# A change to a kernel

A Trainium2 kernel in raw Bass. Each change is traced through the code before it is run; then its result is given, and at the end why.

## The inputs

From the reference program:

~~~python
D_MODEL = 1024
BATCH = 1
SEQ = 256
DEPTH = 1
GRID_W = 64
CTX_LEN = 256
D_MIX = D_MODEL
GLA_WIDTH = D_MIX // 2
GLA_HEADS = 4
GLA_DV = GLA_WIDTH // GLA_HEADS
GLA_DK = GLA_DV // 2
GLA_QK = GLA_HEADS * GLA_DK
GATE_RANK = 16
GATE_NORMALIZER = 16.0
CHUNK = 64
CONV_WIDTH = D_MIX - GLA_WIDTH
CONV_K = 3
N_EXPERTS = 32
TOP_K = 4
D_FF = D_MODEL
SWIGLU_LIMIT = 7.0
SWIGLU_ALPHA = 1.702
MOE_BLOCK = 256
EPS = 1e-6
Q_END = GLA_QK
K_END = Q_END + GLA_QK
V_END = K_END + GLA_WIDTH
R_END = V_END + GLA_WIDTH
AF_END = R_END + GATE_RANK
AB_END = AF_END + GATE_RANK
B_END = AB_END + CONV_WIDTH
C_END = B_END + CONV_WIDTH
PROJ_WIDTH = C_END + CONV_WIDTH
PROJ_SPLITS = (Q_END, K_END, V_END, R_END, AF_END, AB_END, B_END, C_END)
kernel_name = 'hybrid_gla_shortconv_moe_dit'
_drawn_inputs = setup_inputs
def setup_inputs(seed: int = 0) -> dict:
    key = jax.random.key(seed)
    ks = jax.random.split(key, 23)
    def nrm(k, shape, scale):
        return jax.random.normal(k, shape, jnp.float32) * scale
    return {
        'x': nrm(ks[0], (BATCH, SEQ, D_MODEL), 1.0),
        'c': nrm(ks[1], (BATCH, D_MODEL), 1.0),
        'ctx': nrm(ks[2], (BATCH, CTX_LEN, D_MODEL), 1.0),
        'c_ctx': nrm(ks[3], (D_MODEL,), 1.0),
        'w_ada': nrm(ks[4], (DEPTH, D_MODEL, 6 * D_MODEL), D_MODEL ** -0.5),
        'b_ada': nrm(ks[5], (DEPTH, 6 * D_MODEL), 0.01),
        'norm1_w': 1.0 + nrm(ks[6], (DEPTH, D_MODEL), 0.02),
        'w_in': nrm(ks[7], (DEPTH, D_MODEL, PROJ_WIDTH), D_MODEL ** -0.5),
        'a_up_f': nrm(ks[8], (DEPTH, GATE_RANK, GLA_QK), GATE_RANK ** -0.5),
        'a_bias_f': nrm(ks[9], (DEPTH, GLA_QK), 0.5),
        'a_up_b': nrm(ks[10], (DEPTH, GATE_RANK, GLA_QK), GATE_RANK ** -0.5),
        'a_bias_b': nrm(ks[11], (DEPTH, GLA_QK), 0.5),
        'gla_norm_w': 1.0 + nrm(ks[12], (DEPTH, GLA_DV), 0.02),
        'conv_w': nrm(ks[13], (DEPTH, CONV_K, CONV_WIDTH), CONV_K ** -0.5),
        'w_out': nrm(ks[14], (DEPTH, D_MIX, D_MODEL), D_MIX ** -0.5),
        'norm2_w': 1.0 + nrm(ks[15], (DEPTH, D_MODEL), 0.02),
        'router_w': nrm(ks[16], (DEPTH, D_MODEL, N_EXPERTS), D_MODEL ** -0.5),
        'router_b': nrm(ks[17], (DEPTH, N_EXPERTS), 0.01),
        'w_gu': nrm(ks[18], (DEPTH, N_EXPERTS, D_MODEL, 2 * D_FF), D_MODEL ** -0.5),
        'b_gu': nrm(ks[19], (DEPTH, N_EXPERTS, 2 * D_FF), 0.01),
        'w_dn': nrm(ks[20], (DEPTH, N_EXPERTS, D_FF, D_MODEL), D_FF ** -0.5),
        'b_dn': nrm(ks[21], (DEPTH, N_EXPERTS, D_MODEL), 0.01),
        'final_norm_w': 1.0 + nrm(ks[22], (D_MODEL,), 0.02),
    }
def setup_inputs(seed=0):
    import zlib
    import numpy as np
    out = dict(_drawn_inputs(seed))
    spreads = {}
    factors = {'gla_norm_w': 10.329,
     'router_b': 11.22,
     'b_gu': 8.0,
     'b_dn': 29.017,
     'final_norm_w': 24.199,
     'norm2_w': 2.675}
    for name, (base, spread) in spreads.items():
        noise = np.random.default_rng([zlib.crc32(name.encode()), seed]).standard_normal(out[name].shape)
        drawn = base * np.exp(spread * noise) if base else spread * noise
        out[name] = jnp.asarray(drawn.astype(out[name].dtype))
    for name, factor in factors.items():
        out[name] = (out[name] * factor).astype(out[name].dtype)
    return out
~~~

## The kernel

This version passes the check below. Parts that the changes do not touch are left out, as marked.

~~~python
from contextlib import ExitStack
import concourse.bass as bass
from concourse import mybir
F32 = mybir.dt.float32
F32R = mybir.dt.float32r
BF16 = mybir.dt.bfloat16
I32 = mybir.dt.int32
U32 = mybir.dt.uint32
ALU = mybir.AluOpType
ACT = mybir.ActivationFunctionType
AX = mybir.AxisListType
P = 128
D = 1024
KC = D // P
NT = 512
SEQ = 256
GRID_W = 64
HEADS, DK, DV = 4, 64, 128
QK = HEADS * DK
GLA_W = HEADS * DV
CONV_W = D - GLA_W
RANK = 16
CH = 64
NCH = SEQ // CH
E = 32
TOPK = 4
FF = D
LIMIT, ALPHA, EPS = 7.0, 1.702, 1e-6
GATE_NORM = 16.0
# ... lines 30 to 33 left out
TOK = 64
ITEMS = E + (SEQ * TOPK - E) // TOK
GROUP = 4
GROUPS = -(-ITEMS // GROUP)
ICOLS = GROUPS * GROUP + 1
SLOTS = 6
GU, DN = 4, 2
SPLIT = 6
PIECE = SPLIT // 2
HI_BUFS = 3
WHOLE = KC - SPLIT
HEAD_TILES = ([("ada", NT * n) for n in range(5)]
# ... lines 46 to 49 left out
NHEAD = len(HEAD_TILES)
FIRST_SLOT = (-NHEAD) % SLOTS
def head_slot(t):
    return (t + FIRST_SLOT) % SLOTS
def head_nth(t):
    return sum(head_slot(u) == head_slot(t) for u in range(t))
LAST_JOB = ([f"ada{a}" for a in range(5)] + ["qk3", "v3", "r1", "c1", "x1", "b1"]
            + [f"ada{a}" for a in range(5, 10)] + ["wo01", "wo11", "ada10", "ada11"])
HEAD_USES = [sum(head_slot(t) == j for t in range(NHEAD)) for j in range(SLOTS)]
JOBS = {}
BANK_USES = [0] * 8
def add_job(name, bank):
    JOBS[name] = (bank, BANK_USES[bank])
    BANK_USES[bank] += 1
def plan_jobs():
# ... lines 65 to 67 left out
    def job(name, banks):
        n = turn.get(banks, 0)
        turn[banks] = n + 1
        add_job(name, banks[n % len(banks)])
# ... lines 72 to 75 left out
        for half in range(2):
# ... lines 77 to 94 left out
        for half in range(2):
# ... lines 96 to 110 left out
    job("ada9", (1, 0))
    for half in range(2):
        for t in range(2):
            job(f"wo{half}{t}", (4, 5, 6))
    for t in range(10, 12):
        job(f"ada{t}", (1, 0))
    for t in range(2):
        for half in range(2):
            job(f"h2T{t}{half}", (2, 3))
    job("logits", (7,))
    job("rank", (0,))
    job("turn", (1,))
    job("start", (7,))
    job("items", (2,))
    job("bias0", (3,))
    job("bias1", (4,))
def hybrid_layer(nc, x, c, ctx_tok, c_ctx, w_ada, b_ada, norm1_w, w_in, a_up_f, a_bias_f, a_up_b, a_bias_b,
                 gla_norm_w, conv_w, w_out, norm2_w, router_w, router_b, w_gu, b_gu, w_dn, b_dn,
                 final_norm_w, out):
    plan_jobs()
    with ExitStack() as stack:
        base = (nc.sbuf_base + 63) // 64 * 64
        cursor = [base]
        def at(name, shape, dt=F32, offset=None):
            n = 4
            for s in shape[1:]:
                n *= s
            if dt == BF16:
                n //= 2
            n = (n + 31) // 32 * 32
            o = cursor[0] if offset is None else offset
            if offset is None:
                cursor[0] += n
            return nc.alloc_sbuf_tensor_at(name, shape, dt, offset=o)
        ring = at("ring", [P, SLOTS, KC, NT])
        ring_lo = [at(f"ring_lo{j}", [P, KC, NT], F32R, offset=base + 4 * KC * NT * j) for j in range(SLOTS)]
        hn2_at = cursor[0]
# ... lines 148 to 152 left out
        bias_items = at("bias_items", [P, 16, ICOLS])
# ... lines 154 to 160 left out
        eps_col = at("eps_col", [P, 1])
# ... lines 162 to 165 left out
        act_st = at("act_st", [P, KC, 2 * TOK], F32R)
        parts_at = cursor[0]
        hn2_parts = at("hn2_parts", [P, 2, 3, D], BF16)
        w_hi = at("w_hi", [P, HI_BUFS, 2, PIECE, NT], F32R)
        ident_bf = at("ident_bf", [P, P], BF16)
        y_hi = at("y_hi", [P, D], F32R)
        y_lo = at("y_lo", [P, D], F32R)
        pick = at("pick", [P, 2, 2 * TOK], BF16)
        pick_w = at("pick_w", [P, 2, 2 * TOK])
        put = at("put", [P, SEQ], F32R)
        slot_w = at("slot_w", [P, 1])
        gu_b = at("gu_b", [P, 2, 4, TOK])
        gu_c = at("gu_c", [P, 2, 4, TOK])
        sig = at("sig", [P, 2, 2, TOK])
        gated = at("gated", [P, 2, 2, TOK])
        act_full = at("act_full", [P, 2, 2, TOK])
        assert cursor[0] <= nc.sbuf_usable_end, (cursor[0], nc.sbuf_usable_end)
        cursor[0] = loop_at
        hnT_at = cursor[0]
        hnT = at("hnT", [P, 2, KC, SEQ])
        st_at = cursor[0]
        assert parts_at == st_at
        states = at("states", [P, 4, NCH, DV])
        mod = at("mod", [P, 2, D])
        resid = at("resid", [P, 2, D], offset=cursor[0])
        g1_bc = at("g1_bc", [P, D])
        norm_bc = at("norm_bc", [P, D])
        bias_at = cursor[0]
        ada_bias = at("ada_bias", [P, 2, NT])
        v_at = cursor[0]
        v_rows = at("v_rows", [P, 4, GLA_W])
        k_ctx = at("k_ctx", [P, 2, QK])
        yT = at("yT", [P, KC, SEQ])
# ... lines 199 to 206 left out
        call_at = cursor[0]
# ... lines 208 to 217 left out
        sums = at("sums", [P, 16])
# ... lines 219 to 222 left out
        k_end = at("k_end", [P, 4, 2, QK], offset=hn2_at)
        ada_bias4 = at("ada_bias4", [P, 4, NT], offset=v_at)
        r_rows = at("r_rows", [P, 2, GLA_W], offset=h1_at)
        qk_rows = at("qk_rows", [P, 2, 2 * QK], offset=h1_at + 4096)
        q_dec = at("q_dec", [P, 4, SEQ], offset=la_at)
        k_inv = at("k_inv", [P, 4, SEQ], offset=la_at + 4096)
        scores = at("scores", [P, 2, HEADS, 2, CH], offset=cmix_at)
        conv_u = at("conv_u", [P, 4, SEQ], offset=hnT_at + 8192)
        conv_y = at("conv_y", [P, 4, SEQ], offset=hnT_at + 12288)
        o_rows = at("o_rows", [P, 2, GLA_W], offset=hnT_at + 8192)
        o_sq = at("o_sq", [P, 2, GLA_W], offset=hnT_at + 12288)
        keep = at("keep", [P, HEADS, 2, CH], offset=gate_at)
        scaled = at("scaled", [P, GLA_W], offset=gate_at + 2048)
        h2T = at("h2T", [P, KC, SEQ], offset=hnT_at)
        bgu_rows = at("bgu_rows", [E, 2 * FF], offset=hnT_at + 8192)
        bdn_rows = at("bdn_rows", [E, D], offset=hnT_at + 4096)
        r_w = at("r_w", [P, KC, E], offset=cmix_at)
        rt_at = cmix_at + 1024
        r_b = at("r_b", [P, E], offset=rt_at)
        logit = at("logit", [P, 2, E], offset=rt_at + 128)
        top = at("top", [P, 2, 8], offset=rt_at + 384)
        top_i = at("top_i", [P, 2, 8], U32, offset=rt_at + 448)
        top_f = at("top_f", [P, 2, TOPK], offset=rt_at + 512)
        soft = at("soft", [P, 2, TOPK], offset=rt_at + 544)
        soft_s = at("soft_s", [P, 2], offset=rt_at + 576)
        soft_r = at("soft_r", [P, 2], offset=rt_at + 608)
        w_top = at("w_top", [P, 2, TOPK], offset=rt_at + 640)
        sel = at("sel", [P, 2, E], offset=rt_at + 672)
        w_full = at("w_full", [P, 2, E], offset=rt_at + 928)
        pos = at("pos", [P, 2, E], offset=rt_at + 1184)
        e_no = at("e_no", [P, E], offset=rt_at + 1440)
# ... lines 254 to 264 left out
        routeT = at("routeT", [E, 2, SEQ], offset=call_at + 2048)
# ... lines 266 to 270 left out
        bank = [stack.enter_context(nc.psum_tensor(f"bank{b}", [P, NT], F32)) for b in range(8)]
        acc = bank[0:4]
# ... lines 273 to 275 left out
        def sem(name):
            return stack.enter_context(nc.semaphore(name))
        def sems(name, n):
            return [sem(f"{name}{i}") for i in range(n)]
        landed = sems("landed", SLOTS)
        used = sems("used", SLOTS)
# ... lines 282 to 286 left out
        l_xres, l_norm2, l_router, l_bgu, l_bdn, l_fin, stored = (
            sem(n) for n in ("load_xres", "load_norm2", "load_router", "load_bgu", "load_bdn", "load_fin", "stored"))
# ... lines 289 to 292 left out
        mod_ready = sem("mod_ready")
        sq_done, rs_sqrt, rs_done, hn_step, hn_ready = (
            sem(n) for n in ("squares", "roots", "rstd_ready", "hn_scaled", "hn_ready"))
        z_step, e_step, ln_step, la_ready = (sem(n) for n in ("z_step", "exp_step", "ln_step", "la_ready"))
        k_ready, bx, qd_ready = sem("k_end_ready"), sem("b_exp"), sem("qk_decayed")
        conv_step, yconv, st_step, sc_zero = (
            sem(n) for n in ("conv_step", "y_conv", "state_step", "scores_zeroed"))
        o_step, o_sum, o_root, r_sig, r_silu, y_ready = (
            sem(n) for n in ("o_step", "o_sum", "o_root", "r_sigmoid", "r_silu", "y_rows"))
        h1_ready, h_sq, h_root, h_step, hn2_ready = (
            sem(n) for n in ("h1_ready", "h_sq", "h_root", "h_step", "hn2_ready"))
        rt, rt_exp, rt_sel, rt_pos, rt_own, rt_T, tab_ready, it_ready = (
            sem(n) for n in ("route_step", "route_exp", "selected", "positions", "owners", "routeT_ready",
                             "table_ready", "items_ready"))
        part_a, part_r, part_b, part_c = sem("part_0"), sem("part_0_rest"), sem("part_1"), sem("part_2")
        acc_open = sem("acc_open")
        hi_done, lo_done = sem("w_hi_done"), sem("w_lo_done")
        rows_out, folded = sem("gu_rows_out"), sem("folded")
        biased, gate_c, up_c, sig_done, gated_s, actf, acth, act_ready = (
            sem(n) for n in ("gu_biased", "gate_clamped", "up_clamped", "sigmoid", "gated", "act_full",
                                  "act_hi", "act_ready"))
        scattered, turned, put_ready, slot_w_ready = (
            sem(n) for n in ("scattered", "pick_turned", "put_ready", "slot_w_ready"))
        pick_ready, pickw_ready = sem("pick_ready"), sem("pick_w_ready")
        gathered, xs_hi_s, xs_ready = sem("gathered"), sem("xs_hi_ready"), sem("xs_ready")
        yhi_s, ylo_s = sems("y_hi_ready", 2), sems("y_lo_ready", 2)
        f_step, f_sq, f_root = sem("final_step"), sem("final_sq"), sem("final_root")
        def await_bank(eng, name):
            b, n = JOBS[name]
            if n:
                eng.wait_ge(read[b], n)
            return bank[b]
        def await_job(eng, name):
            b, n = JOBS[name]
            eng.wait_ge(full[b], n + 1)
            return bank[b]
        def after_job(eng, name):
            b, n = JOBS[name]
            eng.wait_ge(full[b], n + 1)
        def filled(ins, name):
            ins.then_inc(full[JOBS[name][0]], 1)
        def was_read(ins, name):
            ins.then_inc(read[JOBS[name][0]], 1)
        def after_read(eng, name):
            b, n = JOBS[name]
            eng.wait_ge(read[b], n + 1)
        def tok(g):
            return lambda k: hnT[:, g // 2, k, (g % 2) * P:(g % 2 + 1) * P]
        block = stack.enter_context(nc.Block())
        @block.sync
        def _(sp):
            source = {"ada": w_ada[0], "in": w_in[0], "out": w_out[0]}
            sp.dma_start(c_rows[0:KC, :], c[0].rearrange("(k p) -> k p", p=P)).then_inc(l_c, 16)
            sp.dma_start(c_rows[KC:2 * KC, :], c_ctx.rearrange("(k p) -> k p", p=P)).then_inc(l_c, 16)
            for t, (what, col) in enumerate(HEAD_TILES):
                j, n = head_slot(t), head_nth(t)
                if n:
                    after_job(sp, LAST_JOB[t - SLOTS])
                sp.dma_start(ring[:, j], source[what].rearrange("(k p) n -> p k n", p=P)[:, :, col:col + NT])\
                    .then_inc(landed[j], 16)
                if t in (1, 2):
                    half, src = t - 1, (x, ctx_tok)[t - 1]
                    sp.dma_start(x_mix[half * 64:half * 64 + 64], src[0].rearrange("(m p) n -> p m n", p=64))\
                        .then_inc(l_x, 16)
            for j in range(SLOTS):
                after_job(sp, LAST_JOB[NHEAD - SLOTS + j])
                w, col = (w_gu, NT * j) if j < GU else (w_dn, NT * (j - GU))
                sp.dma_start(ring[:, j], w[0, 0].rearrange("(k p) n -> p k n", p=P)[:, :, col:col + NT])\
                    .then_inc(landed[j], 16)
            sp.wait_ge(tab_ready, 1)
            n_items = sp.value_load(table[0:1, ICOLS:ICOLS + 1], min_val=1, max_val=ITEMS)
            with sp.Fori(0, GROUPS) as g:
                with sp.If(g * GROUP + 1 < n_items):
                    with sp.Fori(0, GROUP) as r:
                        i = sp.snap(g * GROUP + r + 1)
                        with sp.If(i < n_items):
                            e = sp.value_load(table[0:1, bass.ds(i, 1)], min_val=0, max_val=E - 1)
                            for j in range(SLOTS):
                                w = w_gu if j < GU else w_dn
                                col = NT * (j if j < GU else j - GU)
                                sp.wait_ge(used[j], i + 1)
                                sp.dma_start(ring[:, j], w[0][bass.ds(e, 1)].rearrange("e (k p) n -> p (e k) n", p=P)
                                             [:, :, col:col + NT]).then_inc(landed[j], 16)
            for j in range(SLOTS):
                sp.wait_ge(used[j], n_items + 1)
            sp.dma_start(fin_n[:, :], final_norm_w.partition_broadcast(P)).then_inc(l_fin, 16)
            for t in range(2):
                sp.wait_ge(f_step, 10 + 2 * t)
                sp.dma_start(out[0, t * P:(t + 1) * P, :], fin_y[:, t, :]).then_inc(stored, 16)
            sp.wait_ge(stored, 32)
        @block.gpsimd
        def _(pool):
            def made(ins, name=None):
                step[0] += 1
                ins.then_inc(pool_step, 1)
                pool.wait_ge(pool_step, step[0])
                if name:
                    at_step[name] = step[0]
            def select(view, op, base_, pattern, mult, fill):
                return pool.affine_select(out=view, in_=view, compare_op=op, fill=fill, base=base_,
                                          pattern=pattern, channel_multiplier=mult)
# ... lines 394 to 449 left out
                    after_job(pool, "yT1")
                    pool.dma_start(bgu_rows[:, :], b_gu[0]).then_inc(l_bgu, 16)
            pool.wait_ge(ada_used, 10)
            pool.dma_start(r_w[:, :, :], router_w[0].rearrange("(k p) e -> p k e", p=P)).then_inc(l_router, 16)
            pool.dma_start(r_b[:, :], router_b[0].partition_broadcast(P)).then_inc(l_router, 16)
            exact = dict(allow_small_or_imprecise_dtypes=True)
            made(pool.iota(e_no[:, :], pattern=[[1, E]], base=0, channel_multiplier=0, **exact))
            made(pool.iota(i_no[:, :], pattern=[[1, ICOLS]], base=0, channel_multiplier=0, **exact))
            made(pool.iota(i_no64[:, :], pattern=[[TOK, ICOLS]], base=0, channel_multiplier=0, **exact))
            made(pool.iota(limits[:, :], pattern=[[TOK, 3]], base=TOK, channel_multiplier=0, **exact))
            made(pool.iota(e_col[:, :], pattern=[[0, 1]], base=0, channel_multiplier=1, **exact))
            made(pool.memset(below[:, :], 1.0))
            made(pool.memset(tri[:, :], 1.0))
            made(select(below[:, :], ALU.is_gt, 0, [[1, E]], -1, 0.0))
            made(select(tri[:, :], ALU.is_ge, 0, [[1, P]], -1, 0.0), "tables")
            after_job(pool, "logits")
            pool.dma_start(bdn_rows[:, :], b_dn[0]).then_inc(l_bdn, 16)
        @block.scalar
        def _(act):
            def copy(o, i):
                return act.activation(o, i, ACT.Copy)
            act.wait_ge(l_c, 32)
            act.activation(c_sig[:, :], c_rows[:, :], ACT.Sigmoid).then_inc(c_sigd, 1)
            act.wait_ge(l_x, 32)
            for m in range(4):
                act.activation(hnT[:, 0, 4 * (m % 2):4 * (m % 2) + 4, :], x_mix[:, m, :].rearrange("p (a b) -> p a b", a=4),
                               ACT.Square, accum_out=sums[:, m:m + 1]).then_inc(sq_done, 1)
                act.wait_ge(sq_done, m + 1)
            act.wait_ge(pool_step, at_step["ident"])
            act.activation(rstd[:, 0:4], sums[:, 0:4], ACT.Sqrt, bias=eps_col[:, 0:1], scale=1.0 / D)\
                .then_inc(rs_sqrt, 1)
            for m in range(4):
                for half in range(2):
                    ps = await_job(act, f"hnT{m}{half}")
                    src = ps[:, :].rearrange("p (k s t) -> p s k t", k=4, s=2)
                    for s in range(2):
                        ins = copy(hnT[:, s, 4 * half:4 * half + 4, m * 64:(m + 1) * 64], src[:, s])
                        if s:
                            was_read(ins, f"hnT{m}{half}")
            ps = await_job(act, "aa")
            was_read(copy(aT[:, :], ps[0:2 * RANK, :]), "aa")
            for g in range(4):
                ps = await_job(act, f"qk{g}")
                if g < 2:
                    was_read(copy(qk_rows[:, g, :], ps[:, :]), f"qk{g}")
# ... lines 495 to 499 left out
            for g in range(4):
                act.wait_ge(e_step, g + 1)
                act.activation(la[:, g, :], la[:, g, :], ACT.Ln, bias=one_col[:, 0:1]).then_inc(ln_step, 1)
            for g in range(4):
                ps = await_job(act, f"v{g}")
                was_read(copy(v_rows[:, g, :], ps[:, :]), f"v{g}")
            for g in range(4):
                ps = await_job(act, f"kp{g}")
                was_read(act.activation(k_end[:, g], ps[:, :].rearrange("p (d n) -> p d n", d=2), ACT.Exp), f"kp{g}")
            ps = await_job(act, "dec")
            was_read(act.activation(decay[:, :, :].rearrange("p d (g h) -> p d g h", g=4), ps[:, 0:32].rearrange("p (g dp h) -> p dp g h", g=4, dp=4),
                                    ACT.Exp), "dec")
            for t in range(2):
                ps = await_job(act, f"bT{t}")
                src = ps[:, :].rearrange("p (d t) -> p d t", d=4)
                if t == 0:
# ... lines 516 to 518 left out
            for t in range(2):
                ps = await_job(act, f"r{t}")
                was_read(copy(r_rows[:, t, :], ps[:, :]), f"r{t}")
            for half in range(2):
                ps = await_job(act, f"c{half}")
                was_read(copy(conv_u[:, 2 * half:2 * half + 2, :], ps[:, :].rearrange("p (f t) -> p f t", f=2)),
                         f"c{half}")
            for t in range(2):
                ps = await_job(act, f"oi{t}")
                if t == 0:
                    act.wait_ge(yconv, 2)
# ... lines 530 to 533 left out
            for t in range(2):
                act.activation(o_sq[:, t, :], r_rows[:, t, :], ACT.Sigmoid).then_inc(r_sig, 1)
            for t in range(2):
                ps = await_job(act, f"yT{t}")
                was_read(copy(yT[:, 0:4, t * P:(t + 1) * P], ps[:, :].rearrange("p (f t) -> p f t", f=4)), f"yT{t}")
            for t in range(2):
# ... lines 540 to 542 left out
            act.wait_ge(h_sq, 2)
            act.activation(rstd[:, 12:14], sums[:, 12:14], ACT.Sqrt, bias=eps_col[:, 0:1], scale=1.0 / D)\
                .then_inc(h_root, 1)
            for t in range(2):
                act.wait_ge(hn2_ready, t + 1)
                copy(hn2_parts[:, t, 0, :], hn2[:, t, :]).then_inc(part_a, 1)
                for half in range(2):
                    ps = await_job(act, f"h2T{t}{half}")
                    was_read(copy(h2T[:, 4 * half:4 * half + 4, t * P:(t + 1) * P],
                                  ps[:, :].rearrange("p (k t) -> p k t", k=4)), f"h2T{t}{half}")
            act.wait_ge(rt, 3)
            act.activation(soft[:, :, :], soft[:, :, :], ACT.Exp).then_inc(rt_exp, 1)
            for t in range(2):
                act.wait_ge(part_r, t + 1)
                copy(hn2_parts[:, t, 1, :], resid[:, t, :]).then_inc(part_b, 1)
            def biases_out(half):
                ps = await_job(act, f"bias{half}")
                was_read(copy(bias_items[:, 8 * half:8 * half + 8, :],
                              ps[:, 0:8 * ICOLS].rearrange("p (f i) -> p f i", f=8)), f"bias{half}")
            def xs_first():
                copy(xs[:, :, 0:TOK], gather_ps[:, :].rearrange("p (k m) -> p k m", k=KC)).then_inc(xs_hi_s, 1)
            def y_first(h):
                act.activation(y_hi[:, h * NT:(h + 1) * NT], mm[h][:, :], ACT.Copy, scale=slot_w[:, 0:1])\
                    .then_inc(yhi_s[h], 1)
            biases_out(0)
            act.wait_ge(gathered, 1)
            xs_first()
            biases_out(1)
            act.activation(sig[:, 0], gu_c[:, 0, 0:2, :], ACT.Sigmoid, scale=ALPHA)
            act.wait_ge(tab_ready, 1)
            n_items = act.value_load(table[0:1, ICOLS:ICOLS + 1], min_val=1, max_val=ITEMS)
            with act.Fori(0, GROUPS) as g:
                with act.If(g * GROUP < n_items):
                    with act.Fori(0, GROUP) as r:
                        i = act.snap(g * GROUP + r)
                        with act.If(i < n_items):
                            i4 = act.snap(i * GU)
                            def halve(j):
                                act.wait_ge(landed[j], 16 * (i + HEAD_USES[j] + 1))
                                b = (j - HI_BUFS) % SLOTS
                                act.wait_ge(used[b], i + (2 if j >= HI_BUFS else 1))
                                for p in range(2):
                                    k = WHOLE + p * PIECE
                                    copy(w_hi[:, j % HI_BUFS, p], ring[:, j, k:k + PIECE, :]).then_inc(hi_done, 1)
                            def rows(j):
                                act.wait_ge(used[j], i + 2)
                                copy(gu_rows[:, j * NT:(j + 1) * NT], mm[j % 2][:, :]).then_inc(rows_out, 1)
                            def sigmoid(j):
                                act.wait_ge(gate_c, i4 + j + 1)
                                act.activation(sig[:, j % 2], gu_c[:, j % 2, 0:2, :], ACT.Sigmoid, scale=ALPHA)\
                                    .then_inc(sig_done, 1)
                            halve(0)
                            act.wait_ge(used[4], i + 1)
                            act.wait_ge(slot_w_ready, i + 1)
                            y_first(0)
                            halve(1)
                            act.wait_ge(used[5], i + 1)
                            y_first(1)
                            halve(2)
# ... lines 602 to 608 left out
                            act.wait_ge(turned, i + 1)
                            copy(put[:, :], gather_ps[:, 0:SEQ]).then_inc(put_ready, 1)
                            copy(slot_w[:, :], gather_ps[:, SEQ:SEQ + 1]).then_inc(slot_w_ready, 1)
                            sigmoid(2)
                            halve(5)
# ... lines 614 to 617 left out
            for j in range(SLOTS):
                act.wait_ge(used[j], n_items + 1)
            act.wait_ge(slot_w_ready, n_items + 1)
            y_first(0)
            y_first(1)
            act.activation(rstd_f[:, 0:2], eps_col[:, 0:1].broadcast_to([P, 2]), ACT.Sqrt).then_inc(f_sq, 1)
            act.wait_ge(f_sq, 1)
            for t in range(2):
# ... lines 626 to 632 left out
        def _(dve):
            dve.wait_ge(c_sigd, 1)
            dve.tensor_tensor(c_rows[:, :], c_rows[:, :], c_sig[:, :], ALU.mult).then_inc(c_silud, 1)
            ps = await_job(dve, "cT")
            dve.tensor_copy(c_mix[:, :, :, :], ps[:, 0:2 * KC].rearrange("p (s k) -> p k s", s=2)
                            .unsqueeze(3).broadcast_to([P, KC, 2, 64])).then_inc(c_ready, 1)
            was_read(dve.tensor_copy(c_all[:, :, :], ps[:, 0:KC].unsqueeze(2).broadcast_to([P, KC, P])), "cT")
            def landed_bias(t):
                if t < 4:
                    dve.wait_ge(l_bias4, 16)
                    return ada_bias4[:, t, :]
                dve.wait_ge(l_bias[t % 2], 16 * (t // 2 - 1))
                return ada_bias[:, t % 2, :]
            def ada_add(t, dst):
                ps = await_job(dve, f"ada{t}")
                was_read(dve.tensor_tensor(dst, ps[:, :], landed_bias(t), ALU.add), f"ada{t}")
                after_read(dve, f"ada{t}")
                dve.engine_nop().then_inc(ada_used, 1)
            def ada_scale(t, dst, cols):
                ps = await_job(dve, f"ada{t}")
                was_read(dve.scalar_tensor_tensor(out=dst, in0=ps[:, :], scalar=1.0, in1=landed_bias(t),
                                                  op0=ALU.add, op1=ALU.add), f"ada{t}")
                after_read(dve, f"ada{t}")
                ins = dve.tensor_tensor(dst, dst, norm_bc[:, cols], ALU.mult)
                ins.then_inc(ada_used, 1)
# ... lines 658 to 673 left out
            def zrow(g):
                return k_end[:, g].rearrange("p d n -> p (d n)")
            dve.wait_ge(l_abias, 32)
            for g in range(4):
                ps = await_job(dve, f"z{g}")
                was_read(dve.tensor_tensor(zrow(g), ps[:, :], a_bias[:, :], ALU.add), f"z{g}")
                after_read(dve, f"z{g}")
# ... lines 681 to 694 left out
            for t in range(2):
                ps = await_job(dve, f"qkT{t}")
                after_read(dve, f"bT{t}")
                dve.wait_ge(bx, t + 1)
# ... lines 699 to 710 left out
            for half in range(2):
                ps = await_job(dve, f"x{half}")
                after_read(dve, f"c{half}")
                u = conv_u[:, 2 * half:2 * half + 2, :]
# ... lines 715 to 730 left out
            for half in range(2):
                ps = await_job(dve, f"b{half}")
                was_read(dve.tensor_tensor(yT[:, 4 + 2 * half:6 + 2 * half, :],
                                           ps[:, :].rearrange("p (f t) -> p f t", f=2),
# ... lines 735 to 769 left out
            for t in range(2):
                for odd, name in enumerate((f"sce{t}", f"sco{t}")):
                    ps = await_job(dve, name)
                    was_read(dve.copy_predicated(
                        scores[:, t, odd:HEADS:2].rearrange("p h d t -> p h (d t)"),
# ... lines 775 to 777 left out
            for t in range(2):
                after_read(dve, f"oi{t}")
                for odd, name in enumerate((f"oe{t}", f"oo{t}")):
                    ps = await_job(dve, name)
                    dst = o_rows[:, t, :].rearrange("p (h v) -> p h v", h=HEADS)[:, odd:HEADS:2, :]
                    was_read(dve.tensor_tensor(dst, ps[:, 0:2 * DV].rearrange("p (h v) -> p h v", h=2), dst, ALU.add),
# ... lines 784 to 814 left out
            for half in range(2):
                cols = slice(half * NT, (half + 1) * NT)
                for t in range(2):
                    n = 2 * half + t
                    ps = await_job(dve, f"wo{half}{t}")
                    if n:
                        dve.wait_ge(h1_ready, n)
# ... lines 822 to 833 left out
            for t in range(2):
                dve.wait_ge(part_a, t + 1)
                dve.tensor_tensor(resid[:, t, :], hn2[:, t, :], hn2_parts[:, t, 0, :], ALU.subtract)\
                    .then_inc(part_r, 1)
            dve.tensor_copy(ident_bf[:, :], ident[:, :]).then_inc(part_r, 1)
            ada_add(10, g2_bc[:, 0:NT])
            ada_add(11, g2_bc[:, NT:2 * NT])
            dve.wait_ge(l_router, 32)
            ps = await_job(dve, "logits")
            was_read(dve.tensor_tensor(logit[:, :, :], ps[:, 0:2 * E].rearrange("p (t e) -> p t e", t=2),
                                       r_b[:, :].unsqueeze(1).broadcast_to([P, 2, E]), ALU.add), "logits")
# ... lines 845 to 876 left out
            dve.tensor_reduce(w_full[:, :, :], hot_w[:, :, :, :].rearrange("p t j e -> p t e j"), AX.X, ALU.add)\
                .then_inc(rt_pos, 1)
            ps = await_job(dve, "rank")
            dve.wait_ge(rt_sel, 1)
            dve.tensor_tensor(pos[:, :, :], ps[:, 0:2 * E].rearrange("p (t e) -> p t e", t=2), sel[:, :, :], ALU.mult)\
# ... lines 882 to 886 left out
            was_read(dve.tensor_scalar(tiles_e[:, :], tiles_e[:, :], 1.0, None, ALU.add), "rank")
            ps = await_job(dve, "start")
            after_read(dve, "rank")
            dve.tensor_copy(begin_e[:, 0:1], ps[0:E, 0:1]).then_inc(rt_own, 1)
            dve.tensor_tensor(begin_e[:, 1:2], ps[0:E, 0:1], tiles_e[:, :], ALU.add).then_inc(rt_own, 1)
            dve.tensor_scalar(begin_e[:, 2:3], ps[0:E, 0:1], float(TOK), None, ALU.mult).then_inc(rt_own, 1)
            dve.tensor_copy(table[0:1, ICOLS:ICOLS + 1], ps[0:1, 1:2]).then_inc(rt_own, 1)
            dve.wait_ge(rt_own, 4)
            dve.tensor_scalar(own[:, :], i_no[0:E, :], begin_e[:, 0:1], None, ALU.is_ge).then_inc(rt_own, 1)
            dve.wait_ge(rt_own, 5)
            dve.scalar_tensor_tensor(out=own[:, :], in0=i_no[0:E, :], scalar=begin_e[:, 1:2], in1=own[:, :],
                                     op0=ALU.is_lt, op1=ALU.mult).then_inc(rt_own, 1)
            ps = await_job(dve, "turn")
            dve.tensor_scalar(routeT[:, 0, :], ps[0:E, 0:SEQ], begin_e[:, 2:3], None, ALU.add).then_inc(rt_T, 1)
            was_read(dve.tensor_copy(routeT[:, 1, :], ps[0:E, SEQ:2 * SEQ]), "turn")
            for t in range(2):
                dve.wait_ge(part_b, t + 1)
                dve.tensor_tensor(hn2_parts[:, t, 2, :], resid[:, t, :], hn2_parts[:, t, 1, :], ALU.subtract)\
                    .then_inc(part_c, 1)
            ps = await_job(dve, "items")
            dve.tensor_copy(table[0:1, 0:ICOLS], ps[0:1, 4 * ICOLS:5 * ICOLS]).then_inc(tab_ready, 1)
            dve.tensor_tensor(item_pos[:, :, :], ps[:, 0:2 * ICOLS].rearrange("p (t i) -> p t i", t=2),
                              i_no64[:, :].unsqueeze(1).broadcast_to([P, 2, ICOLS]), ALU.subtract)\
                .then_inc(it_ready, 1)
            was_read(dve.tensor_copy(item_w[:, :, :], ps[:, 2 * ICOLS:4 * ICOLS].rearrange("p (t i) -> p t i", t=2)),
                     "items")
            dve.wait_ge(it_ready, 1)
            after_read(dve, "items")
            def make_picks(i):
                for t in range(2):
                    col = item_pos[:, t, bass.ds(i, 1)]
                    dve.tensor_scalar(pick[:, t, :], slot_no[:, :, :].rearrange("p a b -> p (a b)"), col, None,
                                      ALU.is_equal).then_inc(pick_ready, 1)
                    dve.tensor_scalar(pick_w[:, t, :], slot_no[:, :, :].rearrange("p a b -> p (a b)"), col,
                                      item_w[:, t, bass.ds(i, 1)], ALU.is_equal, ALU.mult).then_inc(pickw_ready, 1)
            dve.memset(gu_c[:, 0], 0.0)
            dve.memset(slot_w[:, :], 0.0).then_inc(slot_w_ready, 1)
            dve.memset(put[:, :].bitcast(F32), 0.0).then_inc(put_ready, 1)
            make_picks(0)
            def xs_second():
                dve.tensor_tensor(xs[:, :, TOK:2 * TOK], gather_ps[:, :].rearrange("p (k m) -> p k m", k=KC),
                                  xs[:, :, 0:TOK].bitcast(F32), ALU.subtract).then_inc(xs_ready, 1)
            def y_second(h):
                cols = slice(h * NT, (h + 1) * NT)
                dve.scalar_tensor_tensor(out=y_lo[:, cols], in0=mm[h][:, :], scalar=slot_w[:, 0:1],
                                         in1=y_hi[:, cols].bitcast(F32), op0=ALU.mult, op1=ALU.subtract)\
                    .then_inc(ylo_s[h], 1)
            dve.wait_ge(xs_hi_s, 1)
            xs_second()
            dve.wait_ge(tab_ready, 1)
            n_items = dve.value_load(table[0:1, ICOLS:ICOLS + 1], min_val=1, max_val=ITEMS)
            with dve.Fori(0, GROUPS) as g:
                with dve.If(g * GROUP < n_items):
                    with dve.Fori(0, GROUP) as r:
                        i = dve.snap(g * GROUP + r)
                        with dve.If(i < n_items):
                            i4 = dve.snap(i * GU)
                            i12 = dve.snap(i * 2 * SLOTS)
                            def rest(j, pieces=range(2)):
                                for p in pieces:
                                    k = WHOLE + p * PIECE
                                    dve.wait_ge(hi_done, i12 + 2 * j + p + 1)
                                    dve.tensor_tensor(ring_lo[j][:, k:k + PIECE, :], ring[:, j, k:k + PIECE, :],
                                                      w_hi[:, j % HI_BUFS, p].bitcast(F32), ALU.subtract).then_inc(lo_done, 1)
                            def clamp(j):
                                dve.wait_ge(folded, i4 + j + 1)
                                b = gu_b[:, j % 2]
                                dve.tensor_tensor(b, fold_ps[:, (j % 2) * 256:(j % 2) * 256 + 256]
                                                  .rearrange("p (f t) -> p f t", f=4),
                                                  bias_items[:, 4 * j:4 * j + 4, bass.ds(i, 1)].broadcast_to([P, 4, TOK]),
                                                  ALU.add).then_inc(biased, 1)
                                dve.wait_ge(biased, i4 + j + 1)
                                dve.tensor_scalar(gu_c[:, j % 2, 0:2, :], b[:, 0:2, :], LIMIT, None, ALU.min)\
                                    .then_inc(gate_c, 1)
                                dve.tensor_scalar(gu_c[:, j % 2, 2:4, :], b[:, 2:4, :], LIMIT, -LIMIT, ALU.min, ALU.max)\
                                    .then_inc(up_c, 1)
# ... lines 963 to 1023 left out
        def _(pe):
            def tile_landed(t):
                pe.wait_ge(landed[head_slot(t)], 16 * (head_nth(t) + 1))
            def product(ps, lhs, t, cols=slice(0, NT)):
                for k in range(KC):
                    ins = pe.matmul(ps, lhs(k), ring[:, head_slot(t), k, cols], start=(k == 0), stop=(k == KC - 1))
                return ins
# ... lines 1031 to 1036 left out
            def ada(a, lhs):
                t = HEAD_TILES.index(("ada", NT * a))
                tile_landed(t)
                ps = await_bank(pe, f"ada{a}")
                filled(product(ps[:, :], lhs, t), f"ada{a}")
# ... lines 1042 to 1207 left out
            pe.wait_ge(l_router, 32)
            ps = await_bank(pe, "logits")
            for t in range(2):
                for k in range(KC):
# ... lines 1212 to 1242 left out
            def gather():
                for k in range(KC):
                    for t in range(2):
                        for part in range(3):
                            ins = pe.matmul(gather_ps[:, k * TOK:(k + 1) * TOK], hn2_parts[:, t, part, k * P:(k + 1) * P],
                                            pick[:, t, 0:TOK], start=(t == 0 and part == 0),
                                            stop=(t == 1 and part == 2))
                ins.then_inc(gathered, 1)
            def scatter(last):
                for t in range(2):
                    for h in range(2):
                        for n, src in enumerate((y_hi, y_lo)):
                            ins = pe.matmul(acc[2 * t + h][:, :], put[:, t * P:(t + 1) * P],
                                            src[:, h * NT:(h + 1) * NT], start=False, stop=(last and n == 1),
                                            skip_group_check=True)
                    if last:
                        ins.then_inc(scattered, 1)
            def biases(half):
                ps = await_bank(pe, f"bias{half}")
                for n in range(8):
                    j, part = (8 * half + n) // 4, (8 * half + n) % 4
                    first = 2 * P * (2 * j + part % 2) + part // 2
                    ins = pe.matmul(ps[:, n * ICOLS:(n + 1) * ICOLS], bgu_rows[:, first:first + 2 * P - 1:2], own[:, :],
                                    start=True, stop=True)
                filled(ins, f"bias{half}")
            for j in range(SLOTS):
                pe.nop().then_inc(used[j], 1)
            pe.wait_ge(l_bgu, 16)
            biases(0)
            pe.wait_ge(pick_ready, 2)
            pe.wait_ge(part_c, 2)
            pe.wait_ge(part_r, 3)
            gather()
            biases(1)
            pe.wait_ge(l_bdn, 16)
            for name in ("rank", "turn", "items", "bias0", "ada10", "ada11"):
                after_read(pe, name)
            for t in range(2):
                for h in range(2):
                    ins = pe.matmul(acc[2 * t + h][:, :], routeT[:, 1, t * P:(t + 1) * P],
                                    bdn_rows[:, h * NT:(h + 1) * NT], start=True, stop=False, skip_group_check=True)
            ins.then_inc(acc_open, 1)
            pe.wait_ge(tab_ready, 1)
            after_read(pe, "bias1")
            n_items = pe.value_load(table[0:1, ICOLS:ICOLS + 1], min_val=1, max_val=ITEMS)
            with pe.Fori(0, GROUPS) as g:
                with pe.If(g * GROUP < n_items):
                    with pe.Fori(0, GROUP) as r:
                        i = pe.snap(g * GROUP + r)
                        with pe.If(i < n_items):
                            i4 = pe.snap(i * GU)
                            i12 = pe.snap(i * 2 * SLOTS)
                            def whole(j, lhs, chunks):
                                for k in chunks:
                                    pe.matmul(mm[j % 2][:, :], lhs[:, k, :].bitcast(F32), ring[:, j, k, :],
                                              start=(k == 0), stop=False)
                            def split(j, lhs):
                                for p in range(2):
                                    pe.wait_ge(lo_done, i12 + 2 * j + p + 1)
                                    if j == 4:
                                        pe.wait_ge(act_ready, i4 + 3 + p)
                                    for s in range(PIECE):
                                        k = WHOLE + p * PIECE + s
                                        for n, half in enumerate((w_hi[:, j % HI_BUFS, p, s, :], ring_lo[j][:, k, :])):
                                            ins = pe.matmul(mm[j % 2][:, :], lhs[:, k, :], half,
                                                            start=False, stop=(k == KC - 1 and n == 1))
                                ins.then_inc(used[j], 1)
                            def gate_up(j):
                                pe.wait_ge(landed[j], 16 * (i + HEAD_USES[j] + 1))
                                if j < 2:
                                    pe.wait_ge(ylo_s[j], i + 1)
                                else:
                                    pe.wait_ge(rows_out, i4 + j - 1)
                                whole(j, xs, range(WHOLE))
                                split(j, xs)
                            def fold_rows(j):
                                pe.wait_ge(rows_out, i4 + j + 1)
                                if j:
                                    pe.wait_ge(biased, i4 + j)
                                for part in range(4):
                                    first = 2 * P * (2 * j + part % 2) + part // 2
                                    col = (j % 2) * 256 + part * TOK
                                    ins = pe.matmul(fold_ps[:, col:col + TOK], gu_rows[:, first:first + 2 * P - 1:2],
                                                    fold[:, :], start=True, stop=True)
                                ins.then_inc(folded, 1)
# ... lines 1328 to 1332 left out
                            fold_rows(1)
                            pe.wait_ge(put_ready, i + 1)
                            pe.wait_ge(ylo_s[0], i + 1)
                            pe.wait_ge(ylo_s[1], i + 1)
# ... lines 1337 to 1346 left out
                            fold_rows(2)
                            gate_up(3)
                            pe.wait_ge(landed[4], 16 * (i + HEAD_USES[4] + 1))
                            pe.wait_ge(act_ready, i4 + 1)
                            whole(4, act_st, (0,))
                            fold_rows(3)
                            whole(4, act_st, range(1, WHOLE))
                            pe.wait_ge(pick_ready, 2 * i + 4)
                            pe.wait_ge(put_ready, i + 2)
                            pe.wait_ge(slot_w_ready, i + 2)
                            gather()
                            split(4, act_st)
                            pe.wait_ge(landed[5], 16 * (i + HEAD_USES[5] + 1))
                            whole(5, act_st, range(WHOLE))
                            split(5, act_st)
            pe.wait_ge(put_ready, n_items + 1)
            pe.wait_ge(ylo_s[0], n_items + 1)
            pe.wait_ge(ylo_s[1], n_items + 1)
            scatter(True)
_INS = ['x', 'c', 'ctx', 'c_ctx', 'w_ada', 'b_ada', 'norm1_w', 'w_in', 'a_up_f', 'a_bias_f', 'a_up_b', 'a_bias_b',
        'gla_norm_w', 'conv_w', 'w_out', 'norm2_w', 'router_w', 'router_b', 'w_gu', 'b_gu', 'w_dn', 'b_dn',
        'final_norm_w']
_OUTS = [((1, 256, 1024), 'float32')]
def kernel(**inputs):
    import numpy as _np
    import concourse.bacc as _bacc
    from concourse import mybir as _mybir
    from concourse.bass_utils import run_bass_kernel_spmd as _run
    nc = _bacc.Bacc("TRN2", target_bir_lowering=False, num_devices=1)
    arrays, args = {}, []
    for name in _INS:
        a = _np.ascontiguousarray(inputs[name])
        arrays[f"in_{name}_dram"] = a
        args.append(nc.dram_tensor(f"in_{name}_dram", a.shape, _mybir.dt.from_np(a.dtype), kind="ExternalInput").ap())
    for i, (shape, dtype) in enumerate(_OUTS):
        dt = _mybir.dt.from_np(_np.dtype(dtype))
        args.append(nc.dram_tensor(f"out_{i}_dram", shape, dt, kind="ExternalOutput").ap())
# ... lines 1384 to 1388 left out
~~~

## The check

Each version is built for the chip and then run in the instruction-level simulator with its race detector on. The run must end, and the outputs must be finite and agree with the reference within bounds. A version can fail by a data race, a semaphore race, a deadlock, NaN or inf, wrong values, a read of memory that it has not written, or a refusal by the build. The simulator fills memory that was never written with NaN and refuses most reads of bytes that still belong to an earlier tile.

## Change 1, to the kernel above

~~~diff
--- before.py
+++ after.py
@@ -178,8 +178,11 @@
         gu_c = at("gu_c", [P, 2, 4, TOK])
         sig = at("sig", [P, 2, 2, TOK])
         gated = at("gated", [P, 2, 2, TOK])
+        act_at = cursor[0]
         act_full = at("act_full", [P, 2, 2, TOK])
+        zeros = at("zeros", [P, P], BF16, offset=act_at)
         assert cursor[0] <= nc.sbuf_usable_end, (cursor[0], nc.sbuf_usable_end)
+        loop_end = cursor[0]
         cursor[0] = loop_at
         hnT_at = cursor[0]
         hnT = at("hnT", [P, 2, KC, SEQ])
@@ -235,7 +238,8 @@
         scaled = at("scaled", [P, GLA_W], offset=gate_at + 2048)
         h2T = at("h2T", [P, KC, SEQ], offset=hnT_at)
         bgu_rows = at("bgu_rows", [E, 2 * FF], offset=hnT_at + 8192)
-        bdn_rows = at("bdn_rows", [E, D], offset=hnT_at + 4096)
+        bdn_rows = at("bdn_rows", [E, D], offset=hn2_at)
+        assert call_at + 2048 >= loop_end
         r_w = at("r_w", [P, KC, E], offset=cmix_at)
         rt_at = cmix_at + 1024
         r_b = at("r_b", [P, E], offset=rt_at)
@@ -305,7 +309,6 @@
             sem(n) for n in ("route_step", "route_exp", "selected", "positions", "owners", "routeT_ready",
                              "table_ready", "items_ready"))
         part_a, part_r, part_b, part_c = sem("part_0"), sem("part_0_rest"), sem("part_1"), sem("part_2")
-        acc_open = sem("acc_open")
         hi_done, lo_done = sem("w_hi_done"), sem("w_lo_done")
         rows_out, folded = sem("gu_rows_out"), sem("folded")
         biased, gate_c, up_c, sig_done, gated_s, actf, acth, act_ready = (
@@ -462,7 +465,8 @@
             made(pool.memset(tri[:, :], 1.0))
             made(select(below[:, :], ALU.is_gt, 0, [[1, E]], -1, 0.0))
             made(select(tri[:, :], ALU.is_ge, 0, [[1, P]], -1, 0.0), "tables")
-            after_job(pool, "logits")
+            after_job(pool, "h2T11")
+            pool.wait_ge(part_r, 2)
             pool.dma_start(bdn_rows[:, :], b_dn[0]).then_inc(l_bdn, 16)
         @block.scalar
         def _(act):
@@ -555,20 +559,16 @@
             for t in range(2):
                 act.wait_ge(part_r, t + 1)
                 copy(hn2_parts[:, t, 1, :], resid[:, t, :]).then_inc(part_b, 1)
-            def biases_out(half):
-                ps = await_job(act, f"bias{half}")
-                was_read(copy(bias_items[:, 8 * half:8 * half + 8, :],
-                              ps[:, 0:8 * ICOLS].rearrange("p (f i) -> p f i", f=8)), f"bias{half}")
             def xs_first():
                 copy(xs[:, :, 0:TOK], gather_ps[:, :].rearrange("p (k m) -> p k m", k=KC)).then_inc(xs_hi_s, 1)
             def y_first(h):
                 act.activation(y_hi[:, h * NT:(h + 1) * NT], mm[h][:, :], ACT.Copy, scale=slot_w[:, 0:1])\
                     .then_inc(yhi_s[h], 1)
-            biases_out(0)
+            act.activation(sums[:, 0:1], eps_col[:, 0:1], ACT.Sigmoid)
+            ps = await_job(act, "bias0")
+            was_read(copy(bias_items[:, 0:8, :], ps[:, 0:8 * ICOLS].rearrange("p (f i) -> p f i", f=8)), "bias0")
             act.wait_ge(gathered, 1)
             xs_first()
-            biases_out(1)
-            act.activation(sig[:, 0], gu_c[:, 0, 0:2, :], ACT.Sigmoid, scale=ALPHA)
             act.wait_ge(tab_ready, 1)
             n_items = act.value_load(table[0:1, ICOLS:ICOLS + 1], min_val=1, max_val=ITEMS)
             with act.Fori(0, GROUPS) as g:
@@ -921,6 +921,7 @@
                                       item_w[:, t, bass.ds(i, 1)], ALU.is_equal, ALU.mult).then_inc(pickw_ready, 1)
             dve.memset(gu_c[:, 0], 0.0)
             dve.memset(slot_w[:, :], 0.0).then_inc(slot_w_ready, 1)
+            dve.memset(zeros[:, :], 0.0)
             dve.memset(put[:, :].bitcast(F32), 0.0).then_inc(put_ready, 1)
             make_picks(0)
             def xs_second():
@@ -933,6 +934,9 @@
                     .then_inc(ylo_s[h], 1)
             dve.wait_ge(xs_hi_s, 1)
             xs_second()
+            ps = await_job(dve, "bias1")
+            was_read(dve.tensor_copy(bias_items[:, 8:16, :], ps[:, 0:8 * ICOLS].rearrange("p (f i) -> p f i", f=8)),
+                     "bias1")
             dve.wait_ge(tab_ready, 1)
             n_items = dve.value_load(table[0:1, ICOLS:ICOLS + 1], min_val=1, max_val=ITEMS)
             with dve.Fori(0, GROUPS) as g:
@@ -1265,7 +1269,7 @@
                     ins = pe.matmul(ps[:, n * ICOLS:(n + 1) * ICOLS], bgu_rows[:, first:first + 2 * P - 1:2], own[:, :],
                                     start=True, stop=True)
                 filled(ins, f"bias{half}")
-            for j in range(SLOTS):
+            for j in range(GU):
                 pe.nop().then_inc(used[j], 1)
             pe.wait_ge(l_bgu, 16)
             biases(0)
@@ -1274,14 +1278,15 @@
             pe.wait_ge(part_r, 3)
             gather()
             biases(1)
-            pe.wait_ge(l_bdn, 16)
+            for j in range(GU, SLOTS):
+                pe.nop().then_inc(used[j], 1)
+            pe.wait_ge(put_ready, 1)
             for name in ("rank", "turn", "items", "bias0", "ada10", "ada11"):
                 after_read(pe, name)
-            for t in range(2):
-                for h in range(2):
-                    ins = pe.matmul(acc[2 * t + h][:, :], routeT[:, 1, t * P:(t + 1) * P],
-                                    bdn_rows[:, h * NT:(h + 1) * NT], start=True, stop=False, skip_group_check=True)
-            ins.then_inc(acc_open, 1)
+            for b in range(4):
+                for n in range(0, NT, P):
+                    pe.matmul(acc[b][:, n:n + P], zeros[:, :], ident_bf[:, :], start=True, stop=False,
+                              skip_group_check=True)
             pe.wait_ge(tab_ready, 1)
             after_read(pe, "bias1")
             n_items = pe.value_load(table[0:1, ICOLS:ICOLS + 1], min_val=1, max_val=ITEMS)
@@ -1359,6 +1364,11 @@
                             pe.wait_ge(landed[5], 16 * (i + HEAD_USES[5] + 1))
                             whole(5, act_st, range(WHOLE))
                             split(5, act_st)
+            pe.wait_ge(l_bdn, 16)
+            for t in range(2):
+                for h in range(2):
+                    pe.matmul(acc[2 * t + h][:, :], routeT[:, 1, t * P:(t + 1) * P], bdn_rows[:, h * NT:(h + 1) * NT],
+                              start=False, stop=False, skip_group_check=True)
             pe.wait_ge(put_ready, n_items + 1)
             pe.wait_ge(ylo_s[0], n_items + 1)
             pe.wait_ge(ylo_s[1], n_items + 1)
~~~

### Trace

1. Diff, in order.
- `zeros` [P,P] BF16 is placed at `act_at`, over the start of `act_full`; `loop_end` is recorded.
- `bdn_rows` moves from `hnT_at + 4096` to `hn2_at`, with an assert on `call_at + 2048`.
- `acc_open` is dropped.
- The GpSimd load of `bdn_rows` waits for "h2T11" and `part_r` 2 instead of "logits".
- ACT loses the bias1 copy and the `sig` warm-up, and gains a Sigmoid into `sums[:, 0:1]`.
- DVE gains the `zeros` memset and the bias1 copy.
- On PE the `used[4]`, `used[5]` nops move after `biases(1)`, zero matmuls open banks 0-3, and the `b_dn` product moves after the loop.

2. Space. `zeros` takes 256 bytes inside the 1024 of `act_full`, and the cursor does not advance. From `parts_at` (S) the sizes run: hn2_parts 12288, w_hi 36864, ident_bf 256, y_hi and y_lo 8192, pick 512, pick_w 1024, put 1024, slot_w 32, gu_b and gu_c 4096, sig 1024, gated 1024. So `zeros` is S+66336 to S+66592 and `loop_end` is S+67360. No growth arises.

3. Does `routeT`, now read after the loop, survive it? It starts at `call_at + 2048`, and the new assert puts that at or above `loop_end`. Loop buffers therefore stay below it. The offsets on lines 199-206, 254-264 and 266-270 are left out, so the assert's value and other aliases cannot be checked.

4. What holds the bytes of `zeros` when DVE clears them? The write now comes before `biases(1)`, which still reads `own`. The address of `own` is unprinted, so this cannot be decided. The later owner, `act_full`, is computed from the clamped values, after `folded`. PE issues the zero matmuls before any fold, and the Trainium skill's tensor-engine page says MATMULs start and complete in order. The reuse is closed on that side.

5. Is `zeros` written before PE reads it? DVE issues `dve.memset(zeros[:, :], 0.0)` and then the `put` memset with `put_ready` +1. PE does `pe.wait_ge(put_ready, 1)`. The VectorE queue is a strict FIFO, and the increment sits on a later engine instruction. `ident_bf` is covered by `pe.wait_ge(part_r, 3)`. Both operands are bf16 [128,128], and each output is 128 fp32 columns, which is legal.

6. Four `start=True` matmuls go to one bank. By the Trainium skill's PSUM page each clears the written-bits of the whole 2 KiB bank. After n = 0, 128, 256, 384 only columns 384-511 keep set bits, but all 512 columns hold 0.0. The next full-width write is `scatter` with `start=False`: it overwrites columns 0-383 and adds to 0 in 384-511. Both give the product alone, and set the bits. `y_lo` then accumulates everywhere, so the clearing does no harm. If the loop never scattered, the `b_dn` matmul would fill that role equally.

7. The `b_dn` product. After the last item, acc[2t+h] gets routeT.T @ bdn_rows with `start=False`, then `scatter(True)` adds the last item and increments `scattered`. The sum has the same terms in another order. Before opening, the waits on "rank", "turn", "items", "bias0", "ada10", "ada11" still free banks 0-3.

8. Is the old `hn2` finished when the `b_dn` DMA lands? The visible readers are PE transposes, the ACT copy and the DVE subtract. "h2T11" is the last transpose. `part_r` 2 means both subtracts ended, and each waited on `part_a` t+1, so the ACT copies ended too. Could `fin_n` overwrite `bdn_rows` before the late matmuls? SP loads it after `used[j] >= n_items + 1`, which does not cover those matmuls. The wait on all six slots suggests that `fin_n` sits in the ring, but its line is not printed. A write held back by `scattered` would come after them.

9. `acc_open` has no printed waiter, only the removed increment. The Sigmoid into `sums[:, 0:1]` overwrites a value that ACT's own Sqrt read long before; `eps_col` is a live source. The first real `sig` values come from `sigmoid(j)`, so losing the warm-up removes no needed value.

10. bias1 on DVE. It follows `xs_second`, which needs `xs_hi_s` from ACT after `gathered`. PE issues `biases(1)` without waiting for DVE's `xs_second` or bias1 copy, then `after_read(pe, "bias1")`. No cycle appears. For `clamp(j)`, `folded` comes from PE after that wait, so both halves of `bias_items` are complete: half 0 by the bias0 read, half 1 by `read[4]`. The copy takes 392 fp32 from one PSUM input, which is legal.

11. ACT no longer waits for bias1 to be full. Can `y_first(0)` of item 0 read `mm[0]` while `biases(1)` writes bank 4? Lines 273-275 with `mm` are left out; the moved nops make bank 4 a likely `mm` bank. At i = 0 ACT passes `landed[0]`, `used[3] >= 1`, two copies of 1536 elements, then `used[4] >= 1` and `slot_w_ready >= 1`. Only `used[4]` relates to `biases(1)`, and its first increment is `pe.nop()` after it. The Trainium skill warns that an increment on a trailing nop is not a completion signal, since the sequencer waits only for dispatch. On silicon that edge is weak.

12. Size of the window in step 11. The two halving copies take about 1.5 µs each after `gathered` and `xs_first`. In that time the eight 49-column matmuls and the DVE copy will probably end, so a collision in time is unlikely. The exposure is a detector that denies the nop any order after the preceding matmuls. The two engines' reads of bank 4 do not change data, and overlap in time is equally unlikely.

13. The moved nops and deadlock. `halve(1)` waits `used[4] >= 1` and `halve(2)` waits `used[5] >= 1`; PE supplies both after `biases(1)`, which needs nothing from the ACT loop. SP needs `used[j] >= 2` for item 1, so its counts hold. At the end `used[j] = n_items + 1`, as waited.

14. Forecast. No certain fault emerged. The riskiest new access is ACT's first read of `mm[0]`, ordered after `biases(1)` only by the nop on `used[4]`. PE queue order with `act.wait_ge(used[4], i + 1)` closes it if the simulator keeps nops in engine order, and a data race is the main alternative. Next come the unseen aliases of `zeros`. The version is expected to pass, with moderate confidence.

Verdict before the run: it passes the check (chance of passing: 62 in 100).

### Result

The version failed with a data race.

~~~text
PsumBankConflict: PSUM bank conflict (core 0): Activation READ(bank4) and the earlier PE WRITE(bank4) both use PSUM bank 4, partitions 0-31, and nothing orders them: the earlier instruction is PE instruction #669 and engine Activation is only synchronized with PE instructions through #661.
Prior Instruction I-2235 :  PE Matmult out=[dt.float32@bank4_set+343:[[512, 128], [1, 49]]] in=[dt.float32@own_154_set:[[49, 32], [1, 49]], dt.float32@bgu_rows_130_set+1793:[[2048, 32], [2, 128]]] start_tensor_calc=True stop_tensor_calc=True tile_size=(32, 128) tile_position=(0, 0)  update:S[bank_full4]++1
Current Instruction I-621 : ACT Activation wait:S[slot_w_ready]>=R[Activation_tmp_614] out=[dt.float32r@y_hi_75_set:[[1024, 128], [1, 512]]] in=[dt.float32@bank4_set:[[512, 128], [1, 512]], 0, dt.float32@slot_w_80_set:[[1, 128], [1, 1]], 0] func=ActivationFunctionType.Copy  update:S[y_hi_ready0]++1
~~~

## Trying a fix

Step 11 found it: ACT I-621, `y_first(0)`, reads bank4, while PE #669, the last `biases(1)` matmul, lies beyond #661; the nop on `used[4]` orders nothing. ACT must also follow DVE's bias1 read, so `read[4]` fits better than `full[4]`.

~~~diff
--- before.py
+++ after.py
@@ -593,4 +593,5 @@
                                     .then_inc(sig_done, 1)
                             halve(0)
+                            after_read(act, "bias1")
                             act.wait_ge(used[4], i + 1)
                             act.wait_ge(slot_w_ready, i + 1)
~~~

The DVE copy waits for the last `biases(1)` matmul and raises `read[4]` itself, so ACT's read follows both. `halve(0)` keeps its early start; `halve(1)` and `halve(2)` also come after `own` is read. The count stays reached in later items, and DVE needs only `xs_hi_s`, already given, so no cycle arises. Remaining risks are unprinted aliases of `zeros` and `own`, and `fin_n` against the late `bdn_rows` product. Chance of passing: 80 in 100.

The patched version passed the check.

The run confirms that ordering ACT's read after DVE's bias1 read suffices in the simulator; the patched version was not run on a chip. The patch cures the fault: item 0's `y_first(0)`, and the ACT work queued behind it, can no longer overlap `biases(1)` or the DVE copy. "DVE needs only `xs_hi_s`" is false: its copy also waits for `full[4]` through `await_job(dve, "bias1")`. PE gives that without the ACT loop, so no cycle arises.

## Why change 1 failed

In the passing kernel `biases_out(1)` made ACT wait on `full[4]` and read bank 4 itself, which ordered its later `y_first(0)`. The PSUM page rules that a trailing nop's increment is not a completion signal, because the sequencer waits only for dispatch.

On a chip the order is missing too, and overlapping accesses of one bank and quadrant raise `PSUM_COLLISION`. Whether they overlap in time is not run; two 1536-element copies precede the read.

The trace in hindsight. Steps 12 and 14 went wrong. Step 11 holds: it found the pair and the rule. Step 14 then closed it with "keeps nops in engine order", which nothing printed supports. Step 12 weighed the size of the time window, but the check asks for an order, whatever the timing. Set beside the removed `biases_out(1)` and the entry `job("bias1", (4,))`, the rule already gave the race before the run, provided that `mm[0]` is bank 4, which step 11 held likely and the message confirms.

Step 12 is also false in saying that two engines' reads of bank 4 "do not change data": the PSUM page counts reads against reads as collisions, and colliding readers mostly get wrong data.

The undecided question of step 4, `zeros` against `own`, is not a fault that the check found: the patched version keeps that memset. The byte sums of step 2 and the 392 elements of step 10 recount correctly.

To carry over. When a PSUM read moves to another engine, list what the old engine's removed wait also ordered for its later accesses to that bank, and do not count a semaphore raised by a trailing `nop` as a replacement for the matmul's own increment when no PE wait that covers the matmul, and no drain, stands between them.
